# A change to a kernel

A Trainium2 kernel in Tile for eight cores. Each change is traced through the code before it is run; then its result is given, and at the end why.

## The inputs

From the reference program:

~~~python
D_MODEL = 1024
BATCH = 1
SEQ = 256
DEPTH = 2
ROPE_THETA = 500000.0
NORM_EPS = 1e-6
LN_EPS = 1e-5
Q_BLOCK = 128
N_EVEN = (DEPTH + 1) // 2
N_ODD = DEPTH // 2
A_WIDTH = D_MODEL // 2
A_QK_DIM = 64
A_HEADS = A_WIDTH // (2 * A_QK_DIM)
A_V_DIM = 2 * A_QK_DIM
A_ROT = A_QK_DIM // 4
B_WIDTH = D_MODEL // 2
B_GROUPS = 4
B_GROUP_CH = B_WIDTH // B_GROUPS
B_CHUNK = 128
EVEN_IN = 3 * A_WIDTH + 2 * B_WIDTH
C_WIDTH = D_MODEL // 2
C_WINDOWS = (2, 4, 8, 16)
C_GROUPS = len(C_WINDOWS)
C_GROUP_CH = C_WIDTH // C_GROUPS
D_HEADS = 8
D_NOPE = 64
D_ROPE = 32
D_V = 64
D_Q_RANK = 384
D_KV_RANK = 256
D_WIDTH = D_HEADS * D_V
ODD_IN = C_WIDTH + D_Q_RANK + D_KV_RANK + D_ROPE
FFN_DENSE = 2816
N_EXPERTS = 8
TOP_K = 2
FFN_EXPERT = 3584
kernel_name = "hybrid_diffattn_sgu_pool_mla_moe"
~~~

The reference program's inputs, by name, type and shape, before any split over the cores:

~~~text
x: bfloat16 [1, 256, 1024]
norm_mix_even: bfloat16 [1, 1024]
w_in_even: bfloat16 [1, 1024, 2560]
lam_q1: bfloat16 [1, 64]
lam_k1: bfloat16 [1, 64]
lam_q2: bfloat16 [1, 64]
lam_k2: bfloat16 [1, 64]
subln_g: bfloat16 [1, 128]
sgu_ln_g: bfloat16 [1, 512]
sgu_ln_b: bfloat16 [1, 512]
sgu_w: bfloat16 [1, 4, 128, 128]
sgu_b: bfloat16 [1, 4, 128]
w_out_even: bfloat16 [1, 1024, 1024]
norm_ffn_even: bfloat16 [1, 1024]
ffn_wg: bfloat16 [1, 1024, 2816]
ffn_wu: bfloat16 [1, 1024, 2816]
ffn_wd: bfloat16 [1, 2816, 1024]
norm_mix_odd: bfloat16 [1, 1024]
w_in_odd: bfloat16 [1, 1024, 1184]
pool_w: bfloat16 [1, 4, 128, 128]
pool_scale: bfloat16 [1, 512]
q_norm_g: bfloat16 [1, 384]
w_uq: bfloat16 [1, 384, 768]
kv_norm_g: bfloat16 [1, 256]
w_ukv: bfloat16 [1, 256, 1024]
w_out_odd: bfloat16 [1, 1024, 1024]
norm_ffn_odd: bfloat16 [1, 1024]
router: bfloat16 [1, 1024, 8]
moe_wg: bfloat16 [1, 8, 1024, 3584]
moe_wu: bfloat16 [1, 8, 1024, 3584]
moe_wd: bfloat16 [1, 8, 3584, 1024]
final_norm: bfloat16 [1024]
~~~

## The kernel

This version passes the check below. Parts that the changes do not touch are left out, as marked.

~~~python
import math
import ml_dtypes
import numpy as np
import concourse.bass as bass
import concourse.tile as tile
from concourse import mybir
BF = mybir.dt.bfloat16
FH = mybir.dt.float16
F32 = mybir.dt.float32
I32 = mybir.dt.int32
U32 = mybir.dt.uint32
OP = mybir.AluOpType
AF = mybir.ActivationFunctionType
AX = mybir.AxisListType
GROUPS = [list(range(8))]
ALL8 = ("core_a", "core_b", "hbm")
QUAD = ("core_a", "core_b")
NEG = -1.0e9
def input_shard_spec():
    return {
        "norm_ffn_even": (None, ALL8),
        "norm_mix_odd": (None, ALL8),
# ... lines 23 to 40 left out
def _rope(rot):
    pos = np.arange(256, dtype=np.float32)
    inv = (np.float32(500000.0) ** (-np.arange(0, rot, 2, dtype=np.float32) / np.float32(rot))).astype(np.float32)
    ang = (pos[:, None] * inv[None, :]).astype(np.float32)
    return np.cos(ang).astype(np.float32), np.sin(ang).astype(np.float32)
def _constants():
    i = np.arange(128)
    cf = {}
    cosd, sind = _rope(32)
    cosd, sind = cosd.reshape(2, 128, 16), sind.reshape(2, 128, 16)
    cf["rope"] = np.concatenate([np.concatenate([cosd[c], cosd[c], -sind[c], sind[c]], 1) for c in range(2)], 1)
    cosa, sina = _rope(16)
    pb, pf = [], []
    for r in range(8):
        g, c = r // 2, r % 2
        w = (2, 4, 8, 16)[g]
        t = np.arange(256)[:, None]
        s = (c * 128 + i)[None, :]
        cnt = np.minimum(s + 1, w)
        band = np.where((t <= s) & (t > s - w), 1.0 / cnt, 0.0) - (t == s)
        band = band.reshape(2, 128, 128).transpose(1, 0, 2).reshape(128, 256)
        kind = np.zeros((128, 2), np.float32)
        if 1 <= r < 5:
            kind[0:96, 0] = 1.0
        elif r >= 5:
            kind[0:96 if r < 7 else 64, 1] = 1.0
        pb.append(np.concatenate([band.astype(np.float16).view(ml_dtypes.bfloat16),
                                  kind.astype(ml_dtypes.bfloat16)], axis=1))
        own4 = np.where(i // 16 == r, 4.0 * (i % 16), -4096.0).astype(np.float32)
        own, oth = slice(c * 128, c * 128 + 128), slice(128 - c * 128, 256 - c * 128)
        pf.append(np.concatenate([x for q in (own, oth) for x in (cosa[q], cosa[q], -sina[q], sina[q])] + [np.full((128, 4), r, np.float32), np.repeat(own4[:, None], 2, axis=1), np.full((128, 2), 0.0 if c else NEG, np.float32),
                                                                                            np.repeat((4.0 * (i % 16)).astype(np.float32)[:, None], 2, axis=1), np.repeat((i % 4 - 1.5).astype(np.float32)[:, None], 2, axis=1)], axis=1))
    return cf, np.concatenate(pb, 0), np.concatenate(pf, 0)
class Ordered:
    def __init__(self, tc, eng):
        self._tc, self._eng = tc, eng
    def __getattr__(self, name):
        f = getattr(self._eng, name)
        def call(*a, **k):
            r = f(*a, **k)
            if hasattr(r, "ins"):
                self._tc.keep_in_program_order(r)
            return r
        return call
class Exchange:
    def __init__(self, tc, outs):
        self._cm = tc.collective(replica_groups=GROUPS, shared_outs=outs, sems=len(outs))
        self._cc = self._cm.__enter__()
        self._next = 0
    def send(self, out, in_, **pattern):
        sem = self._cc.sems[self._next]
        self._next += 1
        return sem, self._cc.remote_dma_broadcast_einops(out, in_, remote_sem=sem, **pattern), out
    def wait(self, sent):
        sem, inc, out = sent
        self._cc.wait_inc(sem, inc, acquire=[out])
    def swap(self, out, in_, **pattern):
        self.wait(self.send(out, in_, **pattern))
    def close(self):
        self._cm.__exit__(None, None, None)
def kernel(tc, ins, outs):
    nc = tc.nc
    cf, pb, pf = _constants()
    def pack(parts, dt):
        offs, o = {}, 0
        for k, v in parts.items():
            offs[k] = (o, o + v.shape[1])
            o += v.shape[1]
        return offs, np.ascontiguousarray(np.concatenate([v.astype(dt) for v in parts.values()], axis=1))
# ... lines 110 to 114 left out
    c_ = pid % 2
    g_ = pid // 2
    V, S, T = Ordered(tc, nc.vector), Ordered(tc, nc.scalar), Ordered(tc, nc.tensor)
    G = Ordered(tc, nc.gpsimd)
    Y = Ordered(tc, nc.sync)
    def load(out, in_, eng=None):
        return (eng or nc.sync).dma_start(out=out, in_=in_)
    def stream(out, in_, after=None):
        d = nc.sync.dma_start(out=out, in_=in_)
        if after is not None:
            tc.add_manual_dep(
                d.ins, after.ins.name,
                mybir.DependencyInfo(mybir.DependencyClass.Sync, mybir.DependencyReason.DATA),
                reason="keep the exchange ahead of the loads",
            )
        return d
    with tc.tile_pool(name="const", bufs=1) as kp, tc.tile_pool(name="ring", bufs=7) as wp:
        def kt(shape, dt, name):
            return kp.tile(shape, dt, name=name)
        diff = kt([128, 128], F32, "diff")
        G.iota(diff[:], pattern=[[1, 128]], base=0, channel_multiplier=-1, allow_small_or_imprecise_dtypes=True)
        iota1 = kt([128, 256], FH, "iota1")
        G.iota(iota1[:], pattern=[[1, 256]], base=1, channel_multiplier=0, allow_small_or_imprecise_dtypes=True)
# ... lines 138 to 144 left out
        V.memset(ones[:], 1.0)
        fold = kt([128, 2, 4, 2, 128], FH, "fold")
        CF = kt([128, cf_np.shape[1]], F32, "CF")
        PF = kt([128, pf.shape[1]], F32, "PF")
        ident = kt([128, 128], BF, "ident")
        identh = kt([128, 128], FH, "identh")
        lt_ = kt([128, 128], BF, "lt")
        le_ = kt([128, 128], BF, "le")
        tri = kt([128, 128], BF, "tri")
        V.tensor_scalar(out=ident[:], in0=diff[:], scalar1=0.0, scalar2=None, op0=OP.is_equal)
        V.tensor_scalar(out=identh[:], in0=diff[:], scalar1=0.0, scalar2=None, op0=OP.is_equal)
        V.tensor_scalar(out=lt_[:], in0=diff[:], scalar1=0.0, scalar2=None, op0=OP.is_gt)
        V.tensor_scalar(out=le_[:], in0=diff[:], scalar1=0.0, scalar2=None, op0=OP.is_ge)
        V.tensor_scalar(out=tri[:], in0=diff[:], scalar1=0.0, scalar2=NEG, op0=OP.is_gt, op1=OP.mult)
        consts = {"ident": ident, "identh": identh, "lt": lt_, "le": le_, "tri": tri, "iota1": iota1}
        kb = lambda n: consts[n][:]
        kf = lambda n: CF[:, cf_off[n][0]:cf_off[n][1]]
        h1T = [kt([128, 128], F32, f"h1T{c}") for c in range(2)]
        h2T = [kt([128, 128], F32, f"h2T{c}") for c in range(2)]
        with_nc = nc.allow_non_contiguous_dma(reason="small vectors")
        with_nc.__enter__()
        vecf = kt([128, 25], F32, "vecf")
        rw = kt([128, 8], BF, "rw")
        rwf = kt([128, 8], F32, "rwf")
        fg = kt([128, 256], BF, "fg")
        eps = kt([128, 1], F32, "eps")
        V.memset(eps[:], 1e-6)
        def fill(dst, n):
            for _ in range(n):
                T.matmul(dst, lhsT=fw[:, 0:128], rhs=fw[:, 0:dst.shape[-1]], start=True, stop=True, skip_group_check=True)
        def rpow(out, in_, n):
            G.tensor_tensor(out=out, in0=in_, in1=mhalf[:, 0:n], op=OP.pow)
        NCH = 7
        wgc, wuc, wdq = [None] * NCH, [None] * NCH, [None] * 4
        def slot(pool, name):
            return pool.tile([128, 8192], BF, name=name, tag="slot")
        pieces = []
        def kbytes(ap):
            return 2 * int(np.prod(ap.shape)) / 1000.0 * (1.83 if ap.shape[-1] < 256 else 1.0)
        def gu_alloc(ch):
            t = slot(wp, f"gu{ch}")
            wgc[ch] = t[:, 0:4096].rearrange("p (k f) -> p k f", k=8)
            wuc[ch] = t[:, 4096:8192].rearrange("p (k f) -> p k f", k=8)
            fs = slice(ch * 512, ch * 512 + 512)
            for dst, src in ((wgc[ch], ins["moe_wg"]), (wuc[ch], ins["moe_wu"])):
                v = src[0, 0, :, fs].rearrange("(k p) f -> p k f", p=128)
                for h in range(4):
                    pieces.append((dst[:, 2 * h:2 * h + 2, :], v[:, 2 * h:2 * h + 2, :]))
        def dn_alloc(pool, b):
            t = slot(pool, f"dn{b}")
            wdq[b] = t[:, 0:7168].rearrange("p (k d) -> p k d", k=28)
            v = ins["moe_wd"][0, 0, :, b * 256:b * 256 + 256].rearrange("(k p) d -> p k d", p=128)
            cuts = (0, 7, 14, 21, 24, 27, 28) if b == 3 else (0, 7, 14, 21, 28)
            for lo, hi in zip(cuts, cuts[1:]):
                pieces.append((wdq[b][:, lo:hi, :], v[:, lo:hi, :]))
        def window(kb_, after):
            while pieces and (kb_ is None or kb_ >= 0.5 * kbytes(pieces[0][0])):
                if kb_ is not None:
                    kb_ -= kbytes(pieces[0][0])
                stream(*pieces.pop(0), after=after)
        with tc.tile_pool(name="early", bufs=1) as ep, \
                tc.tile_pool(name="ps", bufs=7, space=bass.MemoryType.PSUM) as pp, \
                tc.tile_pool(name="psf", bufs=1, space=bass.MemoryType.PSUM) as fp:
            def et(shape, dt, name, tag=None, bufs=None):
                kw = {"tag": tag, "bufs": bufs} if tag else {}
                return ep.tile(shape, dt, name=name, **kw)
            def bank(dt=F32):
                return pp.tile([128, 512 if dt == F32 else 1024], dt, name="ps")
# ... lines 213 to 215 left out
            GP = G
# ... lines 217 to 221 left out
            load(x_own[:], ins["x"][0, bass.ds(c_ * 128, 128), :], Y)
            load(x_oth[:], ins["x"][0, bass.ds(128 - c_ * 128, 128), :], Y)
            win = et([128, 8, 640], BF, "win", tag="w10", bufs=1)
            we = ins["w_in_even"][0]
            def win_load(j):
                src = we[:, bass.ds(g_ * 128 + 512 * j, 128)]
                load(win[:, :, j * 128:j * 128 + 128], src.rearrange("(k p) f -> p k f", p=128), Y)
            def lam_load(j):
                load(rows[20 + j:21 + j, 0:64], ins[("lam_q1", "lam_k1", "lam_q2", "lam_k2")[j]][0:1, :], Y)
            win_load(4)
            load(PF[:], d_pf[bass.ds(pid * 128, 128), :], Y)
            win_load(0)
            lam_load(0)
# ... lines 235 to 244 left out
            load(rows[3:4, :], ins["sgu_b"][0, 0:1, :], GP)
            load(rows[4:12, :], ins["norm_ffn_odd"][0, :].rearrange("(k p) -> k p", p=128), GP)
            load(rows[12:16, 0:96], ins["q_norm_g"][0, :].rearrange("(k p) -> k p", p=96), GP)
            load(rows[16:18, 0:96], ins["kv_norm_g"][0, 0:192].rearrange("(k p) -> k p", p=96), GP)
            load(rows[18:19, 0:64], ins["kv_norm_g"][0:1, 192:256], GP)
            load(rows[19:20, :], ins["norm_ffn_odd"][0:1, bass.ds(pid * 128, 128)], GP)
            PB = et([128, 258], BF, "PB")
            bc = et([128, 2, 128], BF, "bc")
            sw = et([128, 128], BF, "sw")
            wo = et([128, 4, 256], BF, "wo")
            ffw = slot(wp, "ffw")
            wgu = [ffw[:, i * 2816:i * 2816 + 2816].rearrange("p (k f) -> p k f", k=8) for i in range(2)]
            load(sw[:], ins["sgu_w"][0, 0, :, :], Y)
# ... lines 258 to 269 left out
            wkv = et([96, 3, 128], BF, "wkv")
            wuqg = et([96, 4, 96], FH, "wuqg")
            wkvg = et([96, 3, 128], FH, "wkvg")
            pw = et([128, 128], BF, "pw")
            wod = et([128, 1024], BF, "wod")
            vps = et([64, 2, 25], F32, "vps")
            wo_ = ins["w_out_odd"][0]
            load(wl[:], wio[:, bass.ds((pid * 7 // 8) * 96 + 512, 96)].rearrange("(k p) f -> p k f", p=128))
            late = [
                (PB[:], d_pb[bass.ds(pid * 128, 128), :]),
                (CF[:], d_cf[:, :]),
                (wuq[:], ins["w_uq"][0].rearrange("(k p) f -> p k f", p=96)),
                (wx[:], wio[:, bass.ds(g_ * 128, 128)].rearrange("(k p) f -> p k f", p=128)),
                (wkv[:, 0:2], ins["w_ukv"][0, 0:192].rearrange("(k p) f -> p k f", p=96)),
                (wkv[0:64, 2], ins["w_ukv"][0, 192:256, :]),
                (pw[:], ins["pool_w"][0, 0, :, :]),
                (rw[:], ins["router"][0]),
                (wod[0:64].rearrange("p (g n) -> p g n", g=4), wo_[0:512, :].rearrange("(g f e) n -> f g (e n)", g=4, e=2)),
                (wod[64:128].rearrange("p (h n) -> p h n", h=8), wo_[512:1024, :].rearrange("(h f) n -> f h n", h=8)),
                (fg[:], ins["final_norm"].rearrange("(b f) -> b f", b=4).unsqueeze(0).to_broadcast([32, 4, 256])),
            ]
            for each in late[:3]:
                stream(*each)
            pieces.extend(late[3:])
            for ch in range(6):
                gu_alloc(ch)
            ident, identh = kb("ident"), kb("identh")
            ones1 = ones[:, 0:1]
            fb = fp.tile([128, 512], F32, name="fb")
            gmf = et([128, 8], F32, "gmf")
            gff = vecf[:, 4:12]
            mask_a = et([128, 128], BF, "mask_a")
            band = PB[:, 0:256].bitcast(FH).rearrange("p (j s) -> p j s", j=2)
            st = et([128, 4], F32, "st")
            rst = et([128, 4], F32, "rst")
            junk = et([128, 1024], BF, "junk")
            xT = [et([128, 8, 128], FH, f"xT{h}") for h in range(2)]
            lnr = et([128, 8, 2], F32, "lnr")
            catR = et([128, 8, 2, 128], FH, "catR", tag="big", bufs=2)
# ... lines 309 to 311 left out
            def xpose(h, xx):
                ps = bank(BF)
                for k in range(8):
                    T.transpose(ps[:, k * 128:k * 128 + 128], xx[:, k * 128:k * 128 + 128], ident)
                for k in (0, 4):
                    V.tensor_tensor(out=xT[h][:, k:k + 4], in0=ps[:, k * 128:k * 128 + 512].rearrange("p (k t) -> p k t", k=4),
                                    in1=gmf[:, k:k + 4].unsqueeze(2).to_broadcast([128, 4, 128]), op=OP.mult)
            def rstd(h, xx):
                S.activation(out=junk[:], in_=xx[:], func=AF.Square, accum_out=st[:, h:h + 1])
                V.tensor_scalar(out=st[:, 2 + h:3 + h], in0=st[:, h:h + 1], scalar1=1.0 / 1024, scalar2=1e-6, op0=OP.mult, op1=OP.add)
                rpow(rst[:, h:h + 1], st[:, 2 + h:3 + h], 1)
            def proj(dst, h, j):
                for k in range(8):
                    T.matmul(dst, lhsT=xT[h][:, k], rhs=win[:, k, j * 128:j * 128 + 128], start=k == 0, stop=k == 7)
            fill(fb[:], 3)
            pgm = bank(BF)
            T.transpose(pgm[:, 0:8], gm[:], ident[0:8, 0:8])
            V.tensor_copy(gmf[:], pgm[:, 0:8])
            xpose(0, x_own)
            rstd(0, x_own)
            xpose(1, x_oth)
            V.tensor_scalar(out=rst[:, 2:3], in0=rst[:, 0:1], scalar1=0.125, scalar2=None, op0=OP.mult)
            fill(fb[:], 1)
            rstd(1, x_oth)
            V.tensor_scalar(out=mask_a[:], in0=ones[:], scalar1=PF[:, 70:71], scalar2=None, op0=OP.mult)
            V.tensor_copy(xsl[:, bass.ds(c_, 1), :].rearrange("p a f -> p (a f)"), x_own[:, bass.ds(pid * 128, 128)])
            V.tensor_copy(xsl[:, bass.ds(1 - c_, 1), :].rearrange("p a f -> p (a f)"), x_oth[:, bass.ds(pid * 128, 128)])
            proj(p_vb[:, 0:128], 0, 4)
            gv = et([128, 128], F32, "gv")
            gu = et([128, 128], F32, "gu")
            lns = et([128, 2], F32, "lns")
            S.activation(out=gv[:], in_=p_vb[:, 0:128], func=AF.Gelu_apprx_tanh, scale=rst[:, 0:1], accum_out=lns[:, 0:1])
            S.activation(out=junk[:, 0:128], in_=gv[:], func=AF.Square, accum_out=lns[:, 1:2])
            s_ln = x1.send(lnr[:].bitcast(U32), lns[:].bitcast(U32), repeat="R p f -> S p R f")
            x1.wait(s_ln)
            def rope(dst, src, scal, C, Sn, n, half, name):
                t1 = et([128, n, 2 * half], F32, "rt" + name)
                t2 = et([128, n, 2 * half], F32, "ru" + name)
                bcst = lambda ap: ap.unsqueeze(1).to_broadcast([128, n, ap.shape[-1]])
                V.scalar_tensor_tensor(out=t1[:], in0=src, scalar=scal, in1=bcst(C), op0=OP.mult, op1=OP.mult)
                V.scalar_tensor_tensor(out=t2[:, :, 0:half], in0=src[:, :, half:], scalar=scal, in1=bcst(Sn[:, 0:half]), op0=OP.mult, op1=OP.mult)
                V.scalar_tensor_tensor(out=t2[:, :, half:], in0=src[:, :, 0:half], scalar=scal, in1=bcst(Sn[:, half:]), op0=OP.mult, op1=OP.mult)
                V.tensor_tensor(out=dst, in0=t1[:], in1=t2[:], op=OP.add)
            qkb = et([128, 3, 2, 64], FH, "qkb")
            vv = et([128, 2, 128], FH, "vv")
            pt = bank(FH)
            qkT = et([128, 384], FH, "qkT")
            def head_in(j, src, h, sc_):
                sv_ = src.rearrange("p (b d) -> p b d", d=64)
                S.activation(out=qkb[:, j, :, 16:64], in_=sv_[:, :, 16:64], func=AF.Copy, scale=rst[:, sc_:sc_ + 1])
                rope(qkb[:, j, :, 0:16], sv_[:, :, 0:16], rst[:, sc_:sc_ + 1], PF[:, 32 * h:32 * h + 16], PF[:, 32 * h + 16:32 * h + 32], 2, 8, f"a{j}")
            proj(p_q[:, 0:128], 0, 0)
# ... lines 364 to 468 left out
            for c in range(2):
                for j in range(8):
                    g, e = j // 2, j % 2
                    T.matmul(ph[c][:, 0:128], lhsT=wo[:, g, e * 128:e * 128 + 128], rhs=catR[:, 2 * g + c, e, :], start=False, stop=j == 7, skip_group_check=True)
            def send_slice(src, hT, gain, name, npiece, nfill, xch, rcv):
                snd = et([128, 260], FH, "snd" + name)
                sq = [et([128, 128], BF, f"sq{name}{c}") for c in range(2)]
                pq = bank()
                for c in range(2):
                    S.activation(out=sq[c][:], in_=src[c], func=AF.Square)
                    V.tensor_scalar(out=snd[:, c * 128:c * 128 + 128], in0=src[c], scalar1=gain, scalar2=None, op0=OP.mult)
                    T.matmul(pq[:, c:c + 1], lhsT=sq[c][:], rhs=ones1, start=True, stop=True)
                window(npiece, V.tensor_copy(snd[:, 256:260].bitcast(F32), pq[:, 0:2]))
                if hT is not None:
                    for c in range(2):
                        S.copy(out=hT[c][:], in_=src[c])
                fill(fb[:], nfill)
                xch.swap(rcv.bitcast(U32), snd[:].bitcast(U32), repeat="R p f -> S p R f")
                ss = et([128, 4], F32, "ss" + name)
                V.tensor_reduce(out=ss[:, 0:2], in_=rcv.bitcast(F32)[:, :, 128:130].rearrange("p r c -> p c r"),
                                axis=AX.X, op=OP.add)
                V.tensor_scalar(out=ss[:, 0:2], in0=ss[:, 0:2], scalar1=1.0 / 1024, scalar2=1e-6, op0=OP.mult, op1=OP.add)
                rpow(ss[:, 2:4], ss[:, 0:2], 2)
                return rcv, ss[:, 2:4], ss[:, 0:2]
# ... lines 493 to 507 left out
            def gu_mm(c, i):
                for k in range(8):
                    T.matmul(pgu[2 * c + i][:, 0:352], lhsT=r1[:, k, c * 128:c * 128 + 128], rhs=wgu[i][:, k, :], start=k == 0, stop=k == 7)
            def gu_act(c):
                sg = et([128, 352], F32, f"sg{c}")
                S.activation(out=sg[:], in_=pgu[2 * c][:, 0:352], func=AF.Silu, scale=rs1[:, c:c + 1])
                V.scalar_tensor_tensor(out=hm[c][:, 0:352], in0=pgu[2 * c + 1][:, 0:352], scalar=rs1[:, c:c + 1], in1=sg[:], op0=OP.mult, op1=OP.mult)
            def hid_t(c):
                for f in range(3):
                    T.transpose(pt3[:, c * 384 + f * 128:c * 384 + f * 128 + 128], hm[c][:, f * 128:f * 128 + 128], identh)
                V.tensor_copy(hT[:, :, c * 128:c * 128 + 128], pt3[:, c * 384:c * 384 + 384].rearrange("p (f t) -> p f t", f=3))
# ... lines 519 to 524 left out
            gu_act(1)
            fy = et([128, 8, 256], FH, "fy", tag="big", bufs=2)
            py = [pgu[0], pgu[1], bank(), None]
            pye = lambda dd, e: py[dd][:, e * 256:e * 256 + 256] if dd < 3 else pgu[2 + e][:, 0:256]
            def dn_mm(c, dd):
                for e in range(2):
                    d = 2 * dd + e
                    for f in range(3):
                        n = 128 if f < 2 else 96
                        T.matmul(pye(dd, e)[:, c * 128:c * 128 + 128], lhsT=wd[0:n, f, d * 128:d * 128 + 128],
                                 rhs=hT[0:n, f, c * 128:c * 128 + 128], start=f == 0, stop=f == 2)
            for dd in range(3):
                dn_mm(0, dd)
            hid_t(1)
            dn_mm(0, 3)
            V.tensor_scalar(out=rwf[:], in0=rw[:], scalar1=vecf[:, 19:20], scalar2=None, op0=OP.mult)
            V.tensor_tensor(out=wuqg[:], in0=wuq[:], in1=vecf[0:96, 12:16].unsqueeze(2).to_broadcast([96, 4, 96]), op=OP.mult)
            V.tensor_tensor(out=wkvg[:, 0:2], in0=wkv[:, 0:2], in1=vecf[0:96, 16:18].unsqueeze(2).to_broadcast([96, 2, 128]), op=OP.mult)
            V.tensor_scalar(out=wkvg[0:64, 2], in0=wkv[0:64, 2], scalar1=vecf[0:64, 18:19], scalar2=None, op0=OP.mult)
            for dd in range(4):
                dn_mm(1, dd)
                dst = fy[:, 2 * dd:2 * dd + 2, :].rearrange("p a t -> p (a t)")
                if dd == 3:
                    S.copy(out=fy[:, 6, :], in_=pye(3, 0))
                    i_fy = V.tensor_copy(fy[:, 7, :], pye(3, 1))
                elif dd % 2:
                    V.tensor_copy(dst, py[dd][:])
                else:
                    S.copy(out=dst, in_=py[dd][:])
            gu_alloc(6)
            window(1150, i_fy)
            S.activation(out=warm[:], in_=rst[:, 0:2], func=AF.Exp)
            fill(fb[:], 10)
            x2.swap(fr[:], fy[:], rearrange="R p S f -> S p R f")
            pf_ = [bank(), bank()]
            for c in range(2):
                for r in range(8):
                    T.matmul(pf_[c][:, 0:128], lhsT=ident, rhs=fr[:, r, c * 128:c * 128 + 128], start=r == 0, stop=r == 7)
                V.tensor_tensor(out=h2T[c][:], in0=pf_[c][:, 0:128], in1=h1T[c][:], op=OP.add)
            r2, rs2, ms2 = send_slice([h[:] for h in h2T], None, vecf[:, 1:2], "2", 1060, 12, x2, rcv2)
            pj = bank()
            for k in range(8):
                T.matmul(pj[0:96, 0:256], lhsT=wl[:, k, :], rhs=r2[:, k, 0:256], start=k == 0, stop=k == 7)
            lat = et([96, 256], FH, "lat")
            lsq = et([96, 256], BF, "lsq")
            lsn = et([128, 4], F32, "lsn")
            S.copy(out=lat[:], in_=pj[0:96, 0:256])
            V.tensor_tensor(out=lsq[:], in0=lat[:], in1=lat[:], op=OP.mult)
            pss = bank()
            for c in range(2):
                T.matmul(pss[:, 2 * c:2 * c + 2], lhsT=lsq[:, c * 128:c * 128 + 128], rhs=PB[0:96, 256:258], start=True, stop=True)
            window(2960, V.tensor_copy(lsn[:], pss[:, 0:4]))
            xc = et([128, 2, 128], FH, "xc")
            pxk = bank()
            for c in range(2):
                for k in range(8):
                    T.matmul(pxk[:, c * 128:c * 128 + 128], lhsT=r2[:, k, c * 128:c * 128 + 128], rhs=wx[:, k, :], start=k == 0, stop=k == 7)
            for c in range(2):
                S.activation(out=xc[:, c, :], in_=pxk[:, c * 128:c * 128 + 128], func=AF.Copy, scale=rs2[:, c:c + 1])
            s_l = x2.send(latR, lat[:], repeat="R p f -> S p R f")
            s_s = x2.send(lsR[:].bitcast(U32), lsn[:].bitcast(U32), repeat="R p f -> S p R f")
            x2.wait(s_l)
            x2.wait(s_s)
            x2.close()
            mr = et([128, 8, 256], FH, "mr", tag="big", bufs=2)
            r3 = kt([128, 8, 256], FH, "r3")
            lgR = kt([128, 8, 18], F32, "lgR")
            x3 = Exchange(tc, [mr[:], lgR[:].bitcast(U32), r3[:]])
            fill(fb[:], 1)
            se = et([128, 4], F32, "se")
            sl = et([128, 4], F32, "sl")
            sv = et([128, 4], F32, "sv")
            V.tensor_scalar(out=se[:, 0:2], in0=ms2, scalar1=96e-6, scalar2=None, op0=OP.mult)
            V.tensor_scalar(out=se[:, 2:4], in0=ms2, scalar1=1e-6, scalar2=None, op0=OP.mult)
            pqk = bank()
            pkv = bank()
            pkp = bank()
            for c in range(2):
                cs = slice(c * 128, c * 128 + 128)
                T.matmul(pkp[:, c * 32:c * 32 + 32], lhsT=latR[64:96, 7, cs], rhs=identh[64:96, 64:96], start=True, stop=True)
            for c in range(2):
                cs = slice(c * 128, c * 128 + 128)
                for j in range(4):
                    T.matmul(pqk[:, c * 96:c * 96 + 96], lhsT=latR[:, 1 + j, cs], rhs=wuqg[:, j, :], start=j == 0, stop=j == 3)
            for c in range(2):
                cs = slice(c * 128, c * 128 + 128)
                for j in range(3):
                    n = 96 if j < 2 else 64
                    T.matmul(pkv[:, c * 128:c * 128 + 128], lhsT=latR[0:n, 5 + j, cs], rhs=wkvg[0:n, j, :], start=j == 0, stop=j == 2)
            ss4 = et([128, 4], F32, "ss4")
            V.tensor_reduce(out=ss4[:].rearrange("p (k c) -> p c k", k=2), in_=lsR[:].rearrange("p r (c k) -> p c k r", c=2), axis=AX.X, op=OP.add)
            for o, w_ in ((0, 96.0 / 384), (2, 1.0 / 256)):
                V.scalar_tensor_tensor(out=sl[:, o:o + 2], in0=ss4[:, o:o + 2], scalar=w_, in1=se[:, o:o + 2], op0=OP.mult, op1=OP.add)
            rpow(sv[:], sl[:], 4)
            mx = et([128, 256], FH, "mx")
            pl = et([128, 128], FH, "pl")
            ppl = bank()
            for j in range(2):
                T.matmul(ppl[:, 0:128], lhsT=xc[:, j, :], rhs=band[:, j, :], start=j == 0, stop=j == 1)
            ps2 = bank()
            T.matmul(ps2[:, 0:128], lhsT=ident, rhs=kb("tri"), start=True, stop=False, skip_group_check=True)
            T.matmul(ps2[:, 256:384], lhsT=ident, rhs=kb("tri"), start=False, stop=False, skip_group_check=True)
            fill(fb[:], 1)
            qb = et([128, 2, 2, 96], FH, "qb")
            vd = et([128, 2, 64], FH, "vd")
            rr_ = et([128, 2, 2, 32], F32, "rr_")
            k1 = et([128, 2, 2, 32], F32, "k1")
            k2 = et([128, 2, 2, 32], F32, "k2")
            rtab = kf("rope").rearrange("p (c t h) -> p c t h", c=2, t=2)
            def rope2(eng, a):
                eng.tensor_tensor(out=k1[:, a], in0=rr_[:, a], in1=rtab[:, :, 0, :], op=OP.mult)
                eng.tensor_tensor(out=k2[:, a, :, 0:16], in0=rr_[:, a, :, 16:32], in1=rtab[:, :, 1, 0:16], op=OP.mult)
                eng.tensor_tensor(out=k2[:, a, :, 16:32], in0=rr_[:, a, :, 0:16], in1=rtab[:, :, 1, 16:32], op=OP.mult)
                eng.tensor_tensor(out=qb[:, a, :, 64:96], in0=k1[:, a], in1=k2[:, a], op=OP.add)
            for c in range(2):
                S.activation(out=rr_[:, 1, c, :], in_=pkp[:, c * 32:c * 32 + 32], func=AF.Copy, scale=rs2[:, c:c + 1])
            rope2(V, 1)
            S.copy(out=pl[:], in_=ppl[:, 0:128])
            poc = ppl
            for e in range(2):
                T.matmul(poc[0:64, 128 + e * 128:256 + e * 128], lhsT=pw[:].rearrange("p (f e) -> p e f", e=2)[:, e, :], rhs=pl[:],
                         start=True, stop=True, skip_group_check=True)
            for c in range(2):
                S.activation(out=rr_[:, 0, c, :], in_=pqk[:, c * 96 + 64:c * 96 + 96], func=AF.Copy, scale=sv[:, c:c + 1])
            for c in range(2):
                S.activation(out=qb[:, 0, c, 0:64], in_=pqk[:, c * 96:c * 96 + 64], func=AF.Copy, scale=sv[:, c:c + 1])
            for c in range(2):
                V.tensor_scalar(out=qb[:, 1, c, 0:64], in0=pkv[:, c * 128:c * 128 + 64], scalar1=sv[:, 2 + c:3 + c], scalar2=None, op0=OP.mult)
            rope2(V, 0)
            fill(fb[:], 4)
            pt4 = [bank(FH), bank(FH)]
            qT = et([96, 512], FH, "qT")
            for a in range(2):
                for c in range(2):
                    T.transpose(pt4[a][0:96, c * 128:c * 128 + 128], qb[:, a, c, :], identh)
            S.copy(out=qT[:, 0:256], in_=pt4[0][0:96, 0:256])
            V.tensor_copy(qT[:, 256:512], pt4[1][0:96, 0:256])
            fill(fb[:], 1)
            T.matmul(ps2[:, 0:128], lhsT=qT[:, 0:128], rhs=qT[:, 256:384], start=False, stop=False, skip_group_check=True)
            T.matmul(ps2[:, 128:384], lhsT=qT[:, 128:256], rhs=qT[:, 256:512], start=False, stop=True, skip_group_check=True)
            fill(fb[:], 6)
            nm2 = et([128, 2], F32, "nm2")
            ls2 = et([128, 2], F32, "ls2")
            rl2 = et([128, 2], F32, "rl2")
            ex2 = et([128, 384], F32, "ex2")
            pr2 = et([128, 384], FH, "pr2")
            pT2 = et([128, 384], FH, "pT2")
            spans = ((0, 128), (128, 384))
            for c, (lo, hi) in enumerate(spans):
                V.tensor_reduce(out=nm2[:, c:c + 1], in_=ps2[:, lo:hi], axis=AX.X, op=OP.max, negate=True)
                S.activation(out=ex2[:, lo:hi], in_=ps2[:, lo:hi], func=AF.Exp, bias=nm2[:, c:c + 1], scale=1.0, accum_out=ls2[:, c:c + 1])
            for e in range(2):
                S.activation(out=mx[0:64, e * 128:e * 128 + 128], in_=poc[0:64, 128 + e * 128:256 + e * 128], func=AF.Copy, scale=vps[:, e, 2:3])
            for c in range(2):
                S.activation(out=vd[:, c, :], in_=pkv[:, c * 128 + 64:c * 128 + 128], func=AF.Copy, scale=sv[:, 2 + c:3 + c])
            pt5 = [pt4[0], bank(FH)]
            for c, (lo, hi) in enumerate(spans):
                V.reciprocal(rl2[:, c:c + 1], ls2[:, c:c + 1])
                V.tensor_scalar(out=pr2[:, lo:hi], in0=ex2[:, lo:hi], scalar1=rl2[:, c:c + 1], scalar2=None, op0=OP.mult)
                for j in range(lo // 128, hi // 128):
                    T.transpose(pt5[c][:, j * 128:j * 128 + 128], pr2[:, j * 128:j * 128 + 128], identh)
            S.copy(out=pT2[:, 0:128], in_=pt5[0][:, 0:128])
            V.tensor_copy(pT2[:, 128:384], pt5[1][:, 128:384])
            po0, po1 = bank(), bank()
            fill(fb[:], 2)
            T.matmul(po0[64:128, 0:128], lhsT=vd[:, 0, :], rhs=pT2[:, 0:128], start=True, stop=True)
            S.copy(out=mx[64:128, 0:128], in_=po0[64:128, 0:128])
            T.matmul(po1[64:128, 0:128], lhsT=vd[:, 0, :], rhs=pT2[:, 128:256], start=True, stop=False)
            T.matmul(po1[64:128, 0:128], lhsT=vd[:, 1, :], rhs=pT2[:, 256:384], start=False, stop=True)
            i_mx = V.tensor_copy(mx[64:128, 128:256], po1[64:128, 0:128])
            window(1700, i_mx)
            fill(fb[:], 10)
            x3.swap(mr[:], mx[:], repeat="R p f -> S p R f")
            p3c = [[bank(), bank()] for _ in range(2)]
            h3T = [et([128, 128], F32, f"h3T{c}") for c in range(2)]
            h3b = [et([128, 128], FH, f"h3b{c}") for c in range(2)]
            sq3 = [et([128, 128], BF, f"sq3{c}") for c in range(2)]
            snd3 = et([128, 256], FH, "snd3")
            lg = et([128, 18], F32, "lg")
            pl3 = bank()
            pt6 = bank(FH)
            for c in range(2):
                for i in range(8):
                    for a in range(2):
                        hs = slice(64 * a, 64 * a + 64)
                        slot_, col = (i, c) if a else (2 * (i // 2) + c, i % 2)
                        T.matmul(p3c[a][c][:, 0:128], lhsT=wod[hs, i * 128:i * 128 + 128], rhs=mr[hs, slot_, col * 128:col * 128 + 128],
                                 start=i == 0, stop=i == 7)
            for c in range(2):
                V.tensor_tensor(out=h3T[c][:], in0=p3c[0][c][:, 0:128], in1=h2T[c][:], op=OP.add)
                V.tensor_tensor(out=h3T[c][:], in0=p3c[1][c][:, 0:128], in1=h3T[c][:], op=OP.add)
                S.activation(out=sq3[c][:], in_=h3T[c][:], func=AF.Square)
            for c in range(2):
                S.copy(out=h3b[c][:], in_=h3T[c][:])
            fill(fb[:], 2)
            for c in range(2):
                T.matmul(pl3[:, c * 9:c * 9 + 8], lhsT=h3T[c][:], rhs=rwf[:], start=True, stop=True)
                T.matmul(pl3[:, c * 9 + 8:c * 9 + 9], lhsT=sq3[c][:], rhs=ones1, start=True, stop=True)
            V.tensor_copy(lg[:], pl3[:, 0:18])
            for c in range(2):
                T.transpose(pt6[:, c * 128:c * 128 + 128], h3b[c][:], identh)
            i_s3 = V.tensor_copy(snd3[:], pt6[:, 0:256])
            window(None, i_s3)
            fill(fb[:], 9)
            s_lg = x3.send(lgR[:].bitcast(U32), lg[:].bitcast(U32), repeat="R p f -> S p R f")
            s_r3 = x3.send(r3[:], snd3[:], repeat="R p f -> S p R f")
            x3.wait(s_lg)
            rd = kt([128, 2, 9], F32, "rd")
            V.tensor_reduce(out=rd[:].rearrange("p c e -> p (c e)"),
                            in_=lgR[:].rearrange("p r x -> p x r"), axis=AX.X, op=OP.add)
            ms = kt([128, 2], F32, "ms")
            rs3 = kt([128, 2], F32, "rs3")
            V.tensor_scalar(out=ms[:], in0=rd[:, :, 8], scalar1=1.0 / 1024, scalar2=1e-6, op0=OP.mult, op1=OP.add)
            rpow(rs3[:], ms[:], 2)
            x3.wait(s_r3)
# ... lines 740 to 742 left out
            for c in range(2):
                V.max(mx8[:, c, :], rd[:, c, 0:8])
            for c in range(2):
                V.max_index(ix8[:, c, :], mx8[:, c, :], rd[:, c, 0:8])
# ... lines 747 to 764 left out
            P = [kt([128, 256], FH, f"P{c}") for c in range(2)]
# ... lines 766 to 770 left out
        with tc.tile_pool(name="late", bufs=1) as lp_, \
                tc.tile_pool(name="acc", bufs=1, space=bass.MemoryType.PSUM) as ap, \
                tc.tile_pool(name="ps2", bufs=4, space=bass.MemoryType.PSUM) as pp, \
                tc.tile_pool(name="ring2", bufs=2) as wp2:
            def lt(shape, dt, name, **kw):
                return lp_.tile(shape, dt, name=name, **kw)
            def bank(dt=F32):
                return pp.tile([128, 512 if dt == F32 else 1024], dt, name="pq")
# ... lines 779 to 786 left out
            yacc = [ap.tile([128, 512], F32, name=f"ya{d}") for d in range(4)]
# ... lines 788 to 806 left out
            PT = lt([128, 2, 2, 128], FH, "PT")
# ... lines 808 to 850 left out
            def scatter(b, ys, dst):
                for c in range(2):
                    T.matmul(pq4[2 + c][:, 0:256], lhsT=PT[:, 0, c, :], rhs=ys[:, 0, :], start=True, stop=False, skip_group_check=True)
                    T.matmul(dynh(pq4[2 + c][:, 0:256]), lhsT=PT[:, 1, c, :], rhs=dynh(ys[:, 1, :]), start=False, stop=True, skip_group_check=True)
                S.copy(out=dst[:, 0, :], in_=pq4[2][:, 0:256])
                V.tensor_copy(dst[:, 1, :], pq4[3][:, 0:256])
# ... lines 857 to 870 left out
            def rows_out(b, src):
                ysb[b] = lt([128, 2, 256], BF, "ys", bufs=2)
                S.copy(out=ysb[b][:, 0, :], in_=src[0])
                V.tensor_copy(ysb[b][:, 1, :], src[1])
            def to_rows(b, yT):
                pys = [pq4[s][:].bitcast(BF) for s in range(2)]
                for s in range(2):
                    for e in range(2):
                        T.transpose(pys[s][:, e * 128:e * 128 + 128], yT[:, e, s * 128:s * 128 + 128], kb("ident"))
                rows_out(b, [p[:, 0:256] for p in pys])
            def down_tm(lo, hi, first, last):
                for f in range(lo, hi):
                    T.matmul(yacc[0][:, 0:256], lhsT=hb[:, f, 0:128], rhs=wdq[3][:, f, :], start=f == first, stop=f == last, skip_group_check=True)
                    oo, ii = yacc[1][:, 0:256], wdq[3][:, f, :]
                    T.matmul(oo if f == first else dynh(oo), lhsT=hb[:, f, 128:256], rhs=ii if f == first else dynh(ii),
                             start=f == first, stop=f == last, skip_group_check=True)
# ... lines 887 to 937 left out
~~~

## The check

Each version is built for the chip and then run in the instruction-level simulator with its race detector on. The run must end, and the outputs must be finite and agree with the reference within bounds. A version can fail by a data race, a semaphore race, a deadlock, NaN or inf, wrong values, a read of memory that it has not written, or a refusal by the build. The simulator fills memory that was never written with NaN and refuses most reads of bytes that still belong to an earlier tile. Tile gives a tile its slot at its first write; tiles of one tag take their slots in the order in which the code first writes them, while other ready work may be reordered; a deadlock over slots is found when the kernel is built.

## Change 1, to the kernel above

~~~diff
--- before.py
+++ after.py
@@ -55,10 +55,10 @@
         g, c = r // 2, r % 2
         w = (2, 4, 8, 16)[g]
         t = np.arange(256)[:, None]
-        s = (c * 128 + i)[None, :]
-        cnt = np.minimum(s + 1, w)
-        band = np.where((t <= s) & (t > s - w), 1.0 / cnt, 0.0) - (t == s)
-        band = band.reshape(2, 128, 128).transpose(1, 0, 2).reshape(128, 256)
+        q = np.arange(256)[None, :]
+        cnt = np.minimum(q + 1, w)
+        band = np.where((t <= q) & (t > q - w), 1.0 / cnt, 0.0) - (t == q)
+        band = np.concatenate([band[0:128, 0:128], band[0:128, 128:256], band[128:256, 128:256]], axis=1)
         kind = np.zeros((128, 2), np.float32)
         if 1 <= r < 5:
             kind[0:96, 0] = 1.0
@@ -148,6 +148,7 @@
         PF = kt([128, pf.shape[1]], F32, "PF")
         ident = kt([128, 128], BF, "ident")
         identh = kt([128, 128], FH, "identh")
+        identf = kt([128, 128], F32, "identf")
         lt_ = kt([128, 128], BF, "lt")
         le_ = kt([128, 128], BF, "le")
         tri = kt([128, 128], BF, "tri")
@@ -248,7 +249,7 @@
             load(rows[16:18, 0:96], ins["kv_norm_g"][0, 0:192].rearrange("(k p) -> k p", p=96), GP)
             load(rows[18:19, 0:64], ins["kv_norm_g"][0:1, 192:256], GP)
             load(rows[19:20, :], ins["norm_ffn_odd"][0:1, bass.ds(pid * 128, 128)], GP)
-            PB = et([128, 258], BF, "PB")
+            PB = et([128, 386], BF, "PB")
             bc = et([128, 2, 128], BF, "bc")
             sw = et([128, 128], BF, "sw")
             wo = et([128, 4, 256], BF, "wo")
@@ -273,6 +274,8 @@
             pw = et([128, 128], BF, "pw")
             wod = et([128, 1024], BF, "wod")
             vps = et([64, 2, 25], F32, "vps")
+            vpc = et([64, 1], F32, "vpc")
+            pwc = et([128, 64], BF, "pwc")
             wo_ = ins["w_out_odd"][0]
             load(wl[:], wio[:, bass.ds((pid * 7 // 8) * 96 + 512, 96)].rearrange("(k p) f -> p k f", p=128))
             late = [
@@ -299,7 +302,7 @@
             gmf = et([128, 8], F32, "gmf")
             gff = vecf[:, 4:12]
             mask_a = et([128, 128], BF, "mask_a")
-            band = PB[:, 0:256].bitcast(FH).rearrange("p (j s) -> p j s", j=2)
+            band = PB[:, 0:384].bitcast(FH).rearrange("p (j s) -> p j s", j=3)
             st = et([128, 4], F32, "st")
             rst = et([128, 4], F32, "rst")
             junk = et([128, 1024], BF, "junk")
@@ -333,6 +336,7 @@
             V.tensor_scalar(out=rst[:, 2:3], in0=rst[:, 0:1], scalar1=0.125, scalar2=None, op0=OP.mult)
             fill(fb[:], 1)
             rstd(1, x_oth)
+            V.tensor_scalar(out=identf[:], in0=diff[:], scalar1=0.0, scalar2=None, op0=OP.is_equal)
             V.tensor_scalar(out=mask_a[:], in0=ones[:], scalar1=PF[:, 70:71], scalar2=None, op0=OP.mult)
             V.tensor_copy(xsl[:, bass.ds(c_, 1), :].rearrange("p a f -> p (a f)"), x_own[:, bass.ds(pid * 128, 128)])
             V.tensor_copy(xsl[:, bass.ds(1 - c_, 1), :].rearrange("p a f -> p (a f)"), x_oth[:, bass.ds(pid * 128, 128)])
@@ -537,6 +541,8 @@
                 dn_mm(0, dd)
             hid_t(1)
             dn_mm(0, 3)
+            V.tensor_copy(pwc[:].unsqueeze(1), pw[:].rearrange("p (f e) -> p e f", e=2)[:, bass.ds(c_, 1), :])
+            V.tensor_copy(vpc[:], vps[:, bass.ds(c_, 1), 2])
             V.tensor_scalar(out=rwf[:], in0=rw[:], scalar1=vecf[:, 19:20], scalar2=None, op0=OP.mult)
             V.tensor_tensor(out=wuqg[:], in0=wuq[:], in1=vecf[0:96, 12:16].unsqueeze(2).to_broadcast([96, 4, 96]), op=OP.mult)
             V.tensor_tensor(out=wkvg[:, 0:2], in0=wkv[:, 0:2], in1=vecf[0:96, 16:18].unsqueeze(2).to_broadcast([96, 2, 128]), op=OP.mult)
@@ -554,14 +560,15 @@
             gu_alloc(6)
             window(1150, i_fy)
             S.activation(out=warm[:], in_=rst[:, 0:2], func=AF.Exp)
-            fill(fb[:], 10)
+            pf_ = [bank(), bank()]
+            for c in range(2):
+                T.matmul(pf_[c][:, 0:128], lhsT=identf[:], rhs=h1T[c][:], start=True, stop=False, skip_group_check=True)
+            fill(fb[:], 9)
             x2.swap(fr[:], fy[:], rearrange="R p S f -> S p R f")
-            pf_ = [bank(), bank()]
             for c in range(2):
                 for r in range(8):
-                    T.matmul(pf_[c][:, 0:128], lhsT=ident, rhs=fr[:, r, c * 128:c * 128 + 128], start=r == 0, stop=r == 7)
-                V.tensor_tensor(out=h2T[c][:], in0=pf_[c][:, 0:128], in1=h1T[c][:], op=OP.add)
-            r2, rs2, ms2 = send_slice([h[:] for h in h2T], None, vecf[:, 1:2], "2", 1060, 12, x2, rcv2)
+                    T.matmul(pf_[c][:, 0:128], lhsT=ident, rhs=fr[:, r, c * 128:c * 128 + 128], start=False, stop=r == 7, skip_group_check=True)
+            r2, rs2, ms2 = send_slice([p[:, 0:128] for p in pf_], h2T, vecf[:, 1:2], "2", 1060, 12, x2, rcv2)
             pj = bank()
             for k in range(8):
                 T.matmul(pj[0:96, 0:256], lhsT=wl[:, k, :], rhs=r2[:, k, 0:256], start=k == 0, stop=k == 7)
@@ -572,7 +579,7 @@
             V.tensor_tensor(out=lsq[:], in0=lat[:], in1=lat[:], op=OP.mult)
             pss = bank()
             for c in range(2):
-                T.matmul(pss[:, 2 * c:2 * c + 2], lhsT=lsq[:, c * 128:c * 128 + 128], rhs=PB[0:96, 256:258], start=True, stop=True)
+                T.matmul(pss[:, 2 * c:2 * c + 2], lhsT=lsq[:, c * 128:c * 128 + 128], rhs=PB[0:96, 384:386], start=True, stop=True)
             window(2960, V.tensor_copy(lsn[:], pss[:, 0:4]))
             xc = et([128, 2, 128], FH, "xc")
             pxk = bank()
@@ -617,13 +624,13 @@
                 V.scalar_tensor_tensor(out=sl[:, o:o + 2], in0=ss4[:, o:o + 2], scalar=w_, in1=se[:, o:o + 2], op0=OP.mult, op1=OP.add)
             rpow(sv[:], sl[:], 4)
             mx = et([128, 256], FH, "mx")
-            pl = et([128, 128], FH, "pl")
+            pl = et([128, 256], FH, "pl")
             ppl = bank()
-            for j in range(2):
-                T.matmul(ppl[:, 0:128], lhsT=xc[:, j, :], rhs=band[:, j, :], start=j == 0, stop=j == 1)
-            ps2 = bank()
-            T.matmul(ps2[:, 0:128], lhsT=ident, rhs=kb("tri"), start=True, stop=False, skip_group_check=True)
-            T.matmul(ps2[:, 256:384], lhsT=ident, rhs=kb("tri"), start=False, stop=False, skip_group_check=True)
+            for j, (i, o) in enumerate(((0, 0), (0, 128), (1, 128))):
+                T.matmul(ppl[:, o:o + 128], lhsT=xc[:, i, :], rhs=band[:, j, :], start=j < 2, stop=j != 1, skip_group_check=True)
+            ps2 = [bank(), bank()]
+            T.matmul(ps2[0][:, 0:128], lhsT=ident, rhs=kb("tri"), start=True, stop=False, skip_group_check=True)
+            T.matmul(ps2[1][:, 128:256], lhsT=ident, rhs=kb("tri"), start=True, stop=False, skip_group_check=True)
             fill(fb[:], 1)
             qb = et([128, 2, 2, 96], FH, "qb")
             vd = et([128, 2, 64], FH, "vd")
@@ -639,19 +646,20 @@
             for c in range(2):
                 S.activation(out=rr_[:, 1, c, :], in_=pkp[:, c * 32:c * 32 + 32], func=AF.Copy, scale=rs2[:, c:c + 1])
             rope2(V, 1)
-            S.copy(out=pl[:], in_=ppl[:, 0:128])
+            S.copy(out=pl[:], in_=ppl[:, 0:256])
             poc = ppl
-            for e in range(2):
-                T.matmul(poc[0:64, 128 + e * 128:256 + e * 128], lhsT=pw[:].rearrange("p (f e) -> p e f", e=2)[:, e, :], rhs=pl[:],
-                         start=True, stop=True, skip_group_check=True)
+            T.matmul(poc[0:64, 256:512], lhsT=pwc[:], rhs=pl[:], start=True, stop=True, skip_group_check=True)
             for c in range(2):
                 S.activation(out=rr_[:, 0, c, :], in_=pqk[:, c * 96 + 64:c * 96 + 96], func=AF.Copy, scale=sv[:, c:c + 1])
             for c in range(2):
                 S.activation(out=qb[:, 0, c, 0:64], in_=pqk[:, c * 96:c * 96 + 64], func=AF.Copy, scale=sv[:, c:c + 1])
+            S.activation(out=mx[0:64, :], in_=poc[0:64, 256:512], func=AF.Copy, scale=vpc[:])
+            for c in range(2):
+                S.activation(out=vd[:, c, :], in_=pkv[:, c * 128 + 64:c * 128 + 128], func=AF.Copy, scale=sv[:, 2 + c:3 + c])
             for c in range(2):
                 V.tensor_scalar(out=qb[:, 1, c, 0:64], in0=pkv[:, c * 128:c * 128 + 64], scalar1=sv[:, 2 + c:3 + c], scalar2=None, op0=OP.mult)
             rope2(V, 0)
-            fill(fb[:], 4)
+            fill(fb[:], 3)
             pt4 = [bank(FH), bank(FH)]
             qT = et([96, 512], FH, "qT")
             for a in range(2):
@@ -660,8 +668,8 @@
             S.copy(out=qT[:, 0:256], in_=pt4[0][0:96, 0:256])
             V.tensor_copy(qT[:, 256:512], pt4[1][0:96, 0:256])
             fill(fb[:], 1)
-            T.matmul(ps2[:, 0:128], lhsT=qT[:, 0:128], rhs=qT[:, 256:384], start=False, stop=False, skip_group_check=True)
-            T.matmul(ps2[:, 128:384], lhsT=qT[:, 128:256], rhs=qT[:, 256:512], start=False, stop=True, skip_group_check=True)
+            T.matmul(ps2[0][:, 0:128], lhsT=qT[:, 0:128], rhs=qT[:, 256:384], start=False, stop=True, skip_group_check=True)
+            T.matmul(ps2[1][:, 0:256], lhsT=qT[:, 128:256], rhs=qT[:, 256:512], start=False, stop=True, skip_group_check=True)
             fill(fb[:], 6)
             nm2 = et([128, 2], F32, "nm2")
             ls2 = et([128, 2], F32, "ls2")
@@ -671,12 +679,8 @@
             pT2 = et([128, 384], FH, "pT2")
             spans = ((0, 128), (128, 384))
             for c, (lo, hi) in enumerate(spans):
-                V.tensor_reduce(out=nm2[:, c:c + 1], in_=ps2[:, lo:hi], axis=AX.X, op=OP.max, negate=True)
-                S.activation(out=ex2[:, lo:hi], in_=ps2[:, lo:hi], func=AF.Exp, bias=nm2[:, c:c + 1], scale=1.0, accum_out=ls2[:, c:c + 1])
-            for e in range(2):
-                S.activation(out=mx[0:64, e * 128:e * 128 + 128], in_=poc[0:64, 128 + e * 128:256 + e * 128], func=AF.Copy, scale=vps[:, e, 2:3])
-            for c in range(2):
-                S.activation(out=vd[:, c, :], in_=pkv[:, c * 128 + 64:c * 128 + 128], func=AF.Copy, scale=sv[:, 2 + c:3 + c])
+                V.tensor_reduce(out=nm2[:, c:c + 1], in_=ps2[c][:, 0:hi - lo], axis=AX.X, op=OP.max, negate=True)
+                S.activation(out=ex2[:, lo:hi], in_=ps2[c][:, 0:hi - lo], func=AF.Exp, bias=nm2[:, c:c + 1], scale=1.0, accum_out=ls2[:, c:c + 1])
             pt5 = [pt4[0], bank(FH)]
             for c, (lo, hi) in enumerate(spans):
                 V.reciprocal(rl2[:, c:c + 1], ls2[:, c:c + 1])
@@ -693,9 +697,11 @@
             T.matmul(po1[64:128, 0:128], lhsT=vd[:, 1, :], rhs=pT2[:, 256:384], start=False, stop=True)
             i_mx = V.tensor_copy(mx[64:128, 128:256], po1[64:128, 0:128])
             window(1700, i_mx)
-            fill(fb[:], 10)
+            p3c = [bank(), bank()]
+            for c in range(2):
+                T.matmul(p3c[c][:, 0:128], lhsT=identf[:], rhs=h2T[c][:], start=True, stop=False, skip_group_check=True)
+            fill(fb[:], 9)
             x3.swap(mr[:], mx[:], repeat="R p f -> S p R f")
-            p3c = [[bank(), bank()] for _ in range(2)]
             h3T = [et([128, 128], F32, f"h3T{c}") for c in range(2)]
             h3b = [et([128, 128], FH, f"h3b{c}") for c in range(2)]
             sq3 = [et([128, 128], BF, f"sq3{c}") for c in range(2)]
@@ -704,18 +710,14 @@
             pl3 = bank()
             pt6 = bank(FH)
             for c in range(2):
-                for i in range(8):
-                    for a in range(2):
-                        hs = slice(64 * a, 64 * a + 64)
-                        slot_, col = (i, c) if a else (2 * (i // 2) + c, i % 2)
-                        T.matmul(p3c[a][c][:, 0:128], lhsT=wod[hs, i * 128:i * 128 + 128], rhs=mr[hs, slot_, col * 128:col * 128 + 128],
-                                 start=i == 0, stop=i == 7)
-            for c in range(2):
-                V.tensor_tensor(out=h3T[c][:], in0=p3c[0][c][:, 0:128], in1=h2T[c][:], op=OP.add)
-                V.tensor_tensor(out=h3T[c][:], in0=p3c[1][c][:, 0:128], in1=h3T[c][:], op=OP.add)
+                for r in range(8):
+                    T.matmul(p3c[c][:, 0:128], lhsT=wod[:, r * 128:r * 128 + 128], rhs=mr[:, r, c * 128:c * 128 + 128],
+                             start=False, stop=r == 7, skip_group_check=True)
+            for c in range(2):
+                V.tensor_copy(h3T[c][:], p3c[c][:, 0:128])
                 S.activation(out=sq3[c][:], in_=h3T[c][:], func=AF.Square)
             for c in range(2):
-                S.copy(out=h3b[c][:], in_=h3T[c][:])
+                V.tensor_copy(h3b[c][:], h3T[c][:])
             fill(fb[:], 2)
             for c in range(2):
                 T.matmul(pl3[:, c * 9:c * 9 + 8], lhsT=h3T[c][:], rhs=rwf[:], start=True, stop=True)
~~~

### Trace

1. The hunks in the diff's order.
- `_constants`: `band` becomes three 128×128 blocks (384 columns) over all 256 positions, no longer cut by `c`.
- `identf`: new F32 128×128 tile in `const`.
- `PB`: 258 to 386 columns.
- `vpc` [64,1] F32 and `pwc` [128,64] BF: new tiles in `early`.
- The `band` view takes `PB[:, 0:384]`, j=3.
- `identf` is written by V after `rstd(1, ...)`.
- `pwc` and `vpc` are copied by V with `bass.ds(c_, 1)`.
- `pf_`: two banks taken before `x2.swap`, seeded with h1T on the PE; the eight `fr` matmuls use `start=False`; `send_slice` reads PSUM and now writes `h2T`.
- `pss` reads `PB[0:96, 384:386]`.
- `pl` widens to 256; `ppl` gets three matmuls; `ps2` becomes two banks.
- `poc` becomes one matmul into columns 256:512; the `mx[0:64]` and `vd` writes move earlier.
- Scores and softmax use `ps2[c]`.
- `p3c`: two banks instead of four, seeded with h2T, K=128 over `wod` and `mr`.
- `h3T` and `h3b` become V copies.

2. Host band. Entry [t,q] has weight 1/cnt for q-w < t <= q, minus 1 on the diagonal. The blocks are (t0,s0), (t0,s1), (t1,s1); (t1,s0) has t > s everywhere, so it is zero. The name `q` is rebound only inside a list comprehension, which has its own scope. `s` has no later use in the printed function; `c` and `i` remain. Width is 384+2 = 386 = the `PB` width. The declaration of `d_pb` is in the lines left out; the load copies `d_pb[bass.ds(pid * 128, 128), :]` whole. The kind columns start at 384, where `pss` now reads.

3. Pool matmuls in bank `ppl`. j=0: xc[:,0] by block 0 into 0:128, start True, stop True. j=1: xc[:,0] by block 1 into 128:256, start True; stop is `j != 1` = False. j=2: xc[:,1] by block 2 into 128:256, start False, stop True. Does the second start damage the first result? The Trainium skill's PSUM page says that `first_mm` clears bits, not data, over the bank. Group 0 is finished, so its data stays, and j=2 finds the bits of 128:256 set by j=1 and adds. Matmuls complete in program order. The sums are right.

4. Then `S.copy(out=pl[:], in_=ppl[:, 0:256])`, and `poc[0:64, 256:512]` is written from `pwc` and `pl`: 256 columns, ending at 512 of 512. The matmul needs `pl`, so it follows the copy. BF against FH operands are both 2-byte types.

5. Who writes `pw` before the new read? Pieces leave in order through `pieces.pop(0)`; `pw` stands before `rw`. The line just after the new copies, `V.tensor_scalar(out=rwf[:], in0=rw[:], ...)`, already needs `rw`; since that read works at this point, the load of `pw` has been issued earlier. Closed by list order.

6. `vps`: its writer is not printed. Between the new read and the old one (`scale=vps[:, e, 2:3]`) no lines are left out and none writes `vps`, so the writer is earlier than both. Shapes: `vps[:, bass.ds(c_, 1), 2]` is [64,1]; the rearranged `pw` slice is [128,1,64], matching `pwc[:].unsqueeze(1)`. V already takes an offset from `c_` in the `xsl` copies. A bf16 offset of one element is element-aligned.

7. Does the new ownership agree at both ends? Core r = 2g+c now computes e=c for both position halves. `wod[0:64]` is laid out "f g (e n)", so column block r holds group r//2, e = r%2. Receiver: `wod[:, r*128:...]` by `mr[:, r, c*128:...]`. For r=0: g0,e0, head 0; r=5: g2,e1, head 5; r=7: g3,e1, head 7. Old rows 64:128 used slot i, column c: the same. Thus the K=128 product sums both halves properly.

8. Seeds. `pf_[c]` gets identf.T @ h1T with start True, then eight adds with start False; `fill` touches only `fb`, in another pool. The seed goes through the PE, so its bits are set on all four quadrants and columns 0:128. Both seed operands are F32, and `h3T` by `rwf` is an F32 pair too. `identf` comes from `diff` by is_equal, written far ahead. `h1T` is written before the printed stretch where it was formerly added; no left-out line lies between the new seed and the place of that add. For `p3c`, `h2T` is written by `S.copy(out=hT[c][:], in_=src[c])`, since `hT` is now `h2T`. The former adds of h1T and h2T are therefore replaced once each, with none doubled.

9. `send_slice` on PSUM: Square by S and tensor_scalar by V read one bank, then S copies again. Could these collide? Tile orders any same-bank pair of two engines within a tensor. V has one PSUM tensor input and `gain` is a pointer scalar.

10. Scores. `ps2[1]`: tri into 128:256 with start True clears the bank; the score matmul into 0:256 overwrites 0:128 (bits clear) and adds on 128:256. That is query block 1 against keys 0 and 1, masked on the second. `ps2[0]` takes block 0. Reads `ps2[c][:, 0:hi - lo]` cover 128 and 256 columns, all written. `ex2[:, lo:hi]` keeps its old layout.

11. Bank slots, seven. At `pf_`: pgu four, py[2], pt3, and two new make eight. Must `pf_` wait on something behind itself? The readers of pgu, py and pt3 are the fy copies and `hid_t`, all earlier and independent of `pf_`. No cycle. After the exchange: pf_ 2, pq, pj, released by copies ahead. At `ps2`: pqk, pkv, pkp, ppl, ps2 two = six. At `pt4`: eight, but the readers of pkp, pqk, ppl and pkv (`rr_`, `pl`, `qb`, `mx`, `vd`) all precede on S and V; moving `vd` and `mx` earlier frees pkv and ppl before the transposes. pt5[1], po0, po1: two ps2, two pt4 and three = seven. `p3c` follows the copies of po0 and po1, then pl3 and pt6. First writes follow code order.

12. Moved reads: `vd` uses `sv[:, 2 + c:3 + c]`, ready from `rpow(sv[:], sl[:], 4)`; `mx` is allocated before. `mx[0:64, :]` and both halves of `mx[64:128]` are full before `x3.swap`. Semaphores: x3 still makes three sends for three outputs, and x2 is unchanged. The new matmuls before each swap touch neither `fr` nor `mr`.

13. Space grows by 512 bytes in `const` and about 650 in `early`; the total cannot be formed from the printed lines.

14. Late steps: `V.tensor_copy(h3T[c][:], p3c[c][:, 0:128])` precedes Square and the `h3b` copy; the operands are legal for V. Nothing printed reads the old `p3c[a][c]` indexing.

15. Weighing: no fault was found. The riskiest new access is the receiver's full-height read of `mr[:, r, ...]` under the changed ownership, closed by the "(g f e) n -> f g (e n)" layout of `wod`; next is the early taking of `pf_`, closed by the fy copies ahead of it. What remains is unseen SBUF headroom. The forecast is a pass.

Verdict before the run: it passes the check (chance of passing: 86 in 100).

### Result

The version passed the check.

## Why change 1 passed

A near version read memory that it had not written, or went out of bounds:

~~~text
concourse.bass_interp.WorkerFailure: Worker process crashed during simulation: 2 (exit code 1), 3 (exit code 1), 4 (exit code 1), 5 (exit code 1), 6 (exit code 1), 7 (exit code 1), 8 (exit code 1)
Worker 2 raised RuntimeError: Attempt to read data for psum tensor ps_830 (id: 38) accessed memory that's potentially conflicting with
- ps_749 (line 213, id: 31)
(The other workers' errors are in this exception's `raised`, and on stderr.)
~~~

From that version to this one:

~~~diff
--- before.py
+++ after.py
@@ -631,5 +631,5 @@
             ps2 = [bank(), bank()]
             T.matmul(ps2[0][:, 0:128], lhsT=ident, rhs=kb("tri"), start=True, stop=False, skip_group_check=True)
-            T.matmul(ps2[1][:, 128:256], lhsT=ident, rhs=kb("tri"), start=False, stop=False, skip_group_check=True)
+            T.matmul(ps2[1][:, 128:256], lhsT=ident, rhs=kb("tri"), start=True, stop=False, skip_group_check=True)
             fill(fb[:], 1)
             qb = et([128, 2, 2, 96], FH, "qb")
~~~

The easiest place to break was the second score bank. Before the change `ps2` was one bank: the tri matmul into `ps2[:, 0:128]` had `start=True`, and the Trainium skill's PSUM page says that this clears the written bits of the whole 2 KiB bank, so the second tri matmul could use `start=False` and overwrite. Now `ps2 = [bank(), bank()]` are two banks, and a clear in `ps2[0]` does nothing for `ps2[1]`. The line that keeps it right is `T.matmul(ps2[1][:, 128:256], ..., start=True, stop=False, ...)`. It clears that bank's bits and writes the mask. The score matmul into `ps2[1][:, 0:256]` with `start=False` then overwrites 0:128, where the bits are clear, and adds on 128:256.

The near version differs only in `start=False` on that line. No matmul then clears the bank under its new owner, so a matmul adds wherever an earlier tile left bits set, which means reading the old tile's bytes. The message says this: a read for `ps_830` met bytes of `ps_749`. That `ps_830` is `ps2[1]` is likely; the message does not name the instruction. The rule is the PSUM page's: without `first_mm`, add where the bit is set. By that page a chip would add stale sums without an error; not run.

The trace in hindsight. Step 10 decided it: it says that the tri matmul with start True clears `ps2[1]`, that the score matmul overwrites 0:128 and that it adds on 128:256, which is exactly what the near version loses. Step 15 ranked the `mr` ownership and the early `pf_` as riskiest and did not list this flag. No step's conclusion is false, but step 11 lists the readers of `pgu` short: `gu_act` reads `pgu` too, and it also stands ahead of `pf_`. Steps 5, 6, 8 and 11 lean partly on left-out lines: where `pw` and `vps` are filled, where `h1T` is written, and whether `pgu` and `pt3` are banks. The pass shows that in the simulator those reads find written bytes and the slots do not deadlock; it also settles the SBUF headroom that step 13 could not total and that the declaration of `d_pb` in step 2 fits.

To carry over. When a change splits one PSUM accumulation tile into several banks, check that the first matmul into each new bank has `start=True`, because the clear made by another bank's first matmul does not reach it.
